# A change to a kernel

A Trainium2 kernel in raw Bass. Each change is traced through the code before it is run; then its result is given, and at the end why.

## The inputs

From the reference program:

~~~python
D_MODEL = 1024
BATCH = 1
SEQ = 256
DEPTH = 1
DEC_BATCH = 8
DEC_SEQ = 1
PAST_LEN = 2048
PAGE_SIZE = 128
CONV_DIM = D_MODEL
CONV_W = 3
HEAD_DIM = 64
N_HEADS = D_MODEL // HEAD_DIM
N_KV = max(N_HEADS // 8, 1)
GROUP = N_HEADS // N_KV
WINDOW = 128
ATTN_BLOCK = 128
ATTN_SCALE = HEAD_DIM ** -0.5
N_BUCKETS = 32
MAX_DISTANCE = 128
NEG_INF = -1e30
N_EXPERTS = 32
TOP_K = 4
D_EXPERT = D_MODEL
SWIGLU_ALPHA = 1.702
SWIGLU_LIMIT = 7.0
MOE_BLOCK = 128
EPS = 1e-5
IN_SPLITS = (CONV_DIM, CONV_DIM, CONV_DIM, N_HEADS * HEAD_DIM, N_KV * HEAD_DIM, N_KV * HEAD_DIM, D_MODEL, D_MODEL)
IN_DIM = sum(IN_SPLITS)
kernel_name = 'hybrid_shortconv_swa_moe_step'
_drawn_inputs = setup_inputs
def setup_inputs(seed: int = 0) -> dict:
    key = jax.random.key(seed)
    ks = jax.random.split(key, 24)
    def nrm(k, shape, s):
        return jax.random.normal(k, shape, jnp.float32) * s
    win_buf = min(WINDOW, PAST_LEN)
    return {
        'x_prompt': nrm(ks[0], (BATCH, SEQ, D_MODEL), 1.0),
        'x_sample': nrm(ks[1], (DEC_BATCH, DEC_SEQ, D_MODEL), 1.0),
        'state_conv': nrm(ks[2], (DEPTH, DEC_BATCH, CONV_W - 1, CONV_DIM), 1.0),
        'cache_k_win': nrm(ks[3], (DEPTH, DEC_BATCH, win_buf, N_KV, HEAD_DIM), 1.0),
        'cache_v_win': nrm(ks[4], (DEPTH, DEC_BATCH, win_buf, N_KV, HEAD_DIM), 1.0),
        'rel_bias': nrm(ks[5], (N_BUCKETS, N_HEADS), 0.5),
        'attn_norm_w': 1.0 + nrm(ks[6], (DEPTH, D_MODEL), 0.01),
        'w_in': nrm(ks[7], (DEPTH, D_MODEL, IN_DIM), D_MODEL ** -0.5),
        'conv_w': nrm(ks[8], (DEPTH, CONV_W, CONV_DIM), CONV_W ** -0.5),
        'q_norm_w': 1.0 + nrm(ks[9], (DEPTH, HEAD_DIM), 0.01),
        'k_norm_w': 1.0 + nrm(ks[10], (DEPTH, HEAD_DIM), 0.01),
        'sinks': nrm(ks[11], (DEPTH, N_HEADS), 0.5),
        'w_out': nrm(ks[12], (DEPTH, D_MODEL, D_MODEL), D_MODEL ** -0.5),
        'ffn_norm_w': 1.0 + nrm(ks[13], (DEPTH, D_MODEL), 0.01),
        'w_router': nrm(ks[14], (DEPTH, D_MODEL, N_EXPERTS), D_MODEL ** -0.5),
        'b_router': nrm(ks[15], (DEPTH, N_EXPERTS), 0.01),
        'w_up': nrm(ks[16], (DEPTH, N_EXPERTS, D_MODEL, 2 * D_EXPERT), D_MODEL ** -0.5),
        'b_up': nrm(ks[17], (DEPTH, N_EXPERTS, 2 * D_EXPERT), 0.01),
        'w_down': nrm(ks[18], (DEPTH, N_EXPERTS, D_EXPERT, D_MODEL), D_EXPERT ** -0.5),
        'b_down': nrm(ks[19], (DEPTH, N_EXPERTS, D_MODEL), 0.01),
    }
def setup_inputs(seed=0):
    import zlib
    import numpy as np
    out = dict(_drawn_inputs(seed))
    spreads = {}
    factors = {'q_norm_w': 8.0,
     'k_norm_w': 4.485,
     'sinks': 41.36,
     'b_up': 8.0,
     'b_down': 8.0,
     'b_router': 2.928}
    for name, (base, spread) in spreads.items():
        noise = np.random.default_rng([zlib.crc32(name.encode()), seed]).standard_normal(out[name].shape)
        drawn = base * np.exp(spread * noise) if base else spread * noise
        out[name] = __import__('jax').numpy.asarray(drawn.astype(out[name].dtype))
    for name, factor in factors.items():
        out[name] = (out[name] * factor).astype(out[name].dtype)
    return out
~~~

## The kernel

This version passes the check below. Parts that the changes do not touch are left out, as marked.

~~~python
from contextlib import ExitStack
import numpy as np
import concourse.bass as bass
from concourse import mybir
from concourse.alu_op_type import AluOpType as ALU
F32 = mybir.dt.float32
BF16 = mybir.dt.bfloat16
I32 = mybir.dt.int32
ACT = mybir.ActivationFunctionType
AX = mybir.AxisListType
D = 1024
SEQ, DEC = 256, 8
NT = SEQ + DEC
KT = D // 128
HD, NKV, GROUP = 64, 2, 8
# ... lines 16 to 18 left out
NE, TOPK = 32, 4
FF = 1024
EPS = 1e-5
NEG = -1e30
ALPHA, LIMIT = 1.702, 7.0
TOK = [(0, 128), (128, 128), (256, DEC)]
CAP = 64
PASSES = -(-NT // CAP)
PAIRS = NE // 2
SLOTS = 6
SLOT = 4096
W_IN_CHUNKS, W_OUT_CHUNKS = 13, 2
FIRST_CHUNKS = W_IN_CHUNKS + W_OUT_CHUNKS
ROWS = 4
UP_CHUNKS, DOWN_CHUNKS = 4, 2
# ... lines 34 to 45 left out
PAIR1_FREED = HALF_FREED + len(FIRST_PLACE)
LOOP_FREED = PAIR1_FREED + 2 * PAIR_CHUNKS - PAIR_CHUNKS
# ... lines 48 to 54 stand in the diff
def constants():
    c = np.zeros((128, C_N), np.float32)
    p = np.arange(128)
    c[:, C_ID:C_ID + 128] = np.eye(128)
# ... lines 59 to 72 left out
def tile_list():
# ... lines 74 to 76 left out
    for c, (kind, half) in enumerate(groups):
# ... lines 78 to 80 left out
CHUNK_COL = {"q": QC, "cg": CG, "xin": XIN, "bg": BG, "gc": GC, "ga": GA}
UNITS = [(0, 0), (1, 0), (0, 4), (1, 4)]
# ... lines 83 to 93 stand in the diff
    after[6].append(("sample_table", 0))
    after[8].append(("cache_cols", 0))
    after[9].append(("cache_cols", 1))
    for u in range(len(UNITS)):
        n = 13 + 7 * u
        for d, what in ((0, "scores"), (1, "bias"), (2, "exp"), (3, "norm"), (5, "turn"), (6, "values")):
            after[n + d].append((what, u))
    for n, what, part in ((15, "s_scores", 0), (16, "s_bias", 0), (18, "s_norm", 0),
                          (21, "s_turn", 0), (24, "s_values", 0), (31, "s_values", 1)):
        after[n].append((what, part))
    after[34].append(("conv_rows", 0))
# ... lines 105 to 117 stand in the diff
          ("part", (3, 6)), ("count", 0), ("part", (6, KT)), ("out", (1, 1)), ("ahead", 1), ("x_cols", 4),
          ("rms", 1), ("logits", 1), ("gather", 1), ("count", 1)]
FILLS_OF = {"tile": 0, "square_in": 0, "split": 0, "qknorm": 0, "scores": 0, "bias": 0, "exp": 0, "norm": 0, "turn": 0, "s_norm": 0, "out": 0, "rms": 0,
            "s_split": 0, "part": 0, "ahead": 0, "gather": 0, "s_scores": 2}
FILL, _n = {}, 0
for _s in STEPS + BRANCH + [("x_turn", n) for n in range(4)]:
    _n += FILLS_OF.get(_s[0], 1)
    FILL[_s] = _n
# ... lines 126 to 132 left out
HN_HALVES = [(0, 0), (1, 0), (0, 1), (1, 1)]
BY_ACT = ("cg", "gc", "ga")
# ... lines 135 to 141 stand in the diff
    def next(self):
        self.n = self.n + 1
        return self.n
def build(nc, x_prompt, x_sample, state_conv, cache_k, cache_v, rel_bias, attn_norm_w, w_in, conv_w, q_norm_w,
          k_norm_w, sinks, w_out, ffn_norm_w, w_router, b_router, w_up, b_up, w_down, b_down, consts,
          y_prompt, y_sample, conv_prompt, k_prompt, v_prompt, conv_sample, k_sample, v_sample):
    with ExitStack() as ctx:
        def sb(name, shape, dt=F32):
            return ctx.enter_context(nc.sbuf_tensor(name, shape, dt))
        def sem(name):
            return ctx.enter_context(nc.semaphore(name))
        ring = sb("ring", [128, SLOTS, SLOT])
        x = sb("x", [128, 3, D])
        hn = sb("hn", [128, 3, D])
        cst = sb("cst", [128, C_N])
        rows = sb("rows", [128, 128])
        cols = sb("cols", [128, V_N])
# ... lines 159 to 171 left out
        tmp = sb("tmp", [128, 2, NT])
        rt = sb("rt", [128, NT])
        stat = sb("stat", [128, 64])
# ... lines 175 to 185 left out
        hT = one.take(KT * NT).rearrange("p (k n) -> p k n", k=KT)
        yc = one.take(KT * NT).rearrange("p (k n) -> p k n", k=KT)
        ya = one.take(KT * NT).rearrange("p (k n) -> p k n", k=KT)
        cx = one.take(KT * (NT + 2)).rearrange("p (k n) -> p k n", k=KT)
# ... lines 190 to 195 stand in the diff
        hn_flat = hn[:].rearrange("p m d -> p (m d)")
        k_cache = ya.rearrange("p k n -> p (k n)")[:, 0:1024].rearrange("p (b f) -> p b f", b=DEC)
# ... lines 198 to 267 left out
        zeros = table.rearrange("p h s -> p (h s)")[:, 0:256].bitcast(BF16)
        rev_sb = prob.rearrange("p h s -> p (h s)")[0:NH, 0:3 * WIN]
        rev_down = prob.rearrange("p h s -> p (h s)")[0:NH, 3 * WIN:4 * WIN]
        ident = cst[:, C_ID:C_ID + 128]
        pA = ctx.enter_context(nc.psum_tensor("pA", [128, 2048], F32))
        pB = ctx.enter_context(nc.psum_tensor("pB", [128, 2, 512], F32))
# ... lines 274 to 281 stand in the diff
        sink_loaded = sem("sink_loaded")
        ring_full = [sem(f"ring_full{s}") for s in range(SLOTS)]
# ... lines 284 to 290 left out
        misc_full = sem("misc_full")
        misc_free = sem("misc_free")
        tile_full = sem("tile_full")
        tile_free_dve = sem("tile_free_dve")
        tile_free_act = sem("tile_free_act")
        warm_ready = sem("warm_ready")
        cleared = sem("cleared")
        norm_sq = sem("norm_sq")
# ... lines 299 to 307 stand in the diff
        sink_col_loaded = sem("sink_col_loaded")
        sq_ready = sem("sq_ready")
# ... lines 310 to 372 left out
        def first_xs(n):
            return pB[:, n, 0:256] if n < 2 else pA[:, 512 * n:512 * n + 256]
        block = ctx.enter_context(nc.Block())
# ... lines 376 to 400 stand in the diff
                    parts = w_in_chunk(c)
                else:
                    n = c - W_IN_CHUNKS
                    wo = w_out[:, 512 * n:512 * n + 512].rearrange("(t p) n -> p t n", p=128)
                    dst = ring[:, place(c), :].rearrange("p (t n) -> p t n", t=KT)
                    parts = [(dst[:, t:t + 4], wo[:, t:t + 4]) for t in (0, 4)]
                for dst, src in parts:
                    sp.dma_start(dst, src).then_inc(ring_full[place(c)], 16)
            up = w_up.rearrange("(i e) (q p r) n -> e q i p (r n)", e=2, p=128, r=ROWS)
            down = w_down.rearrange("(i e) (p r) n -> e i p (r n)", e=2, p=128)
            def rows_of(b, i):
                src = up[b // 2, b % 2, bass.ds(i, 1)] if b < UP_CHUNKS else down[b - UP_CHUNKS, bass.ds(i, 1)]
                return src.rearrange("a p n -> (a p) n")
            def whole(b, i, turn):
                u = UNIT[turn % UNITS_KEPT]
                sp.dma_start(unit(u), rows_of(b, i)).then_inc(unit_full[u], 16)
            def half(b, i, turn, h):
                u = UNIT[turn % UNITS_KEPT]
                f = slice(SLOT * h, SLOT * h + SLOT)
                sp.dma_start(unit(u)[:, f], rows_of(b, i)[:, f]).then_inc((unit_half, unit_full)[h][u], 16)
            def pair(pairs2, odd, i):
                for b in range(PAIR_CHUNKS):
                    turn = (ODD if odd else EVEN) + b
                    sp.wait_ge(ring_free, 2 * PAIR_CHUNKS * pairs2 + (LOOP_FREED + turn - UNITS_KEPT + 1))
# ... lines 425 to 491 left out
            sp.wait_ge(final_stored, 16 * 8)
            with sp.If(over > 0):
# ... lines 494 to 498 left out
                sp.wait_ge(final_stored, 16 * 16)
        @block.gpsimd
        def _(pool):
            pool.dma_start(conv_row[0:2 * DEC, :],
                           state_conv.rearrange("b j d -> (b j) d")).then_inc(state_loaded, 16)
            pool.wait_ge(misc_free, FILL["bias_table", 0])
# ... lines 505 to 511 left out
            def load_table(t0):
                for kv in range(NKV):
                    h0 = kv * GROUP + t0
# ... lines 515 to 521 stand in the diff
                           cache_k[:, 1:WIN].rearrange("b s h d -> b (s h d)")).then_inc(stored, 16)
            pool.dma_start(v_sample[0, :, 0:WIN - 1].rearrange("b s h d -> b (s h d)"),
                           cache_v[:, 1:WIN].rearrange("b s h d -> b (s h d)")).then_inc(stored, 16)
            pool.wait_ge(misc_free, FILL["v_rows", 0])
# ... lines 526 to 529 left out
            pool.wait_ge(misc_free, FILL["k_rows", 0])
# ... lines 531 to 534 left out
            pool.wait_ge(misc_free, FILL["conv_rows", 1])
            pool.dma_start(conv_prompt[0, 0], conv_row[0:2, :]).then_inc(stored, 16)
            pool.dma_start(conv_sample[0, :, 1, :], conv_row[2:2 + DEC, :]).then_inc(stored, 16)
            pool.wait_ge(misc_free, FILL["values", 3])
            for src, raw, loaded in ((b_up, raw_up, bias_loaded[0]), (b_down, raw_down, bias_loaded[1])):
                for j in range(3):
                    pool.dma_start(raw[32 * j:32 * j + 32], src).then_inc(loaded, 16)
# ... lines 542 to 567 stand in the diff
                              bass.AP(sinks.tensor, sinks.offset + kv * GROUP, [[0, 128], [1, GROUP]])).then_inc(sink_loaded, 16)
            sigs = 0
            for what, a in STEPS:
                if what == "square_in":
                    act.wait_ge(tile_free_dve, 1 if a == 0 else a + 2)
                    if a >= 2:
                        act.wait_ge(misc_free, FILL["square", a - 2])
                    src = kT if a == 0 else qT[:, a - 1, :]
                    nc.scalar.activation(tmp[:, a % 2, :], src, ACT.Square).then_inc(sq_ready, 1)
                elif what == "qknorm":
                    act.wait_ge(misc_free, FILL["square", a])
                    nc.scalar.activation(rt[:], rt[:], ACT.Sqrt).then_inc(rt_out, 1)
                elif what == "tile":
                    kind, _, _, t = TILES[a]
                    if kind == "cg":
                        act.wait_ge(tile_full, a + 1)
                        nc.scalar.activation(cx[:, t, 2:], pB[:, a % 2, 0:NT], ACT.Copy).then_inc(tile_free_act, 1)
                    elif kind in ("gc", "ga"):
# ... lines 586 to 588 left out
                        else:
                            act.wait_ge(misc_free, FILL["square", 8])
# ... lines 591 to 600 left out
                elif what == "turn":
# ... lines 602 to 605 left out
                    for b in range(blocks):
                        ins = nc.scalar.activation(probT[:, b].rearrange("p h q -> p (h q)"),
                                                   pA[:, b * 1024:(b + 1) * 1024], ACT.Copy)
                    ins.then_inc(probT_ready, 1)
                elif what == "split":
# ... lines 611 to 618 left out
                    for j in range(a // 2, 3):
                        rows_ = slice(32 * j, 32 * j + 32)
                        ins = nc.scalar.activation(parts[rows_, :], raw[rows_], ACT.Copy)
                    ins.then_inc(bias_cast, 1)
# ... lines 623 to 627 left out
            for what, a in BRANCH:
                if what == "out":
                    a, half = a
                    r = TOK[a][1]
                    for h in ((0, 1) if a == 2 else (half,)):
                        halves += 1
                        act.wait_ge(x_added, halves)
                        f = slice(512 * h, 512 * h + 512)
                        ins = nc.scalar.activation(hn[0:r, a, f], x[0:r, a, f], ACT.Square,
                                                   accum_out=stat[0:r, 2 * a + h:2 * a + h + 1])
                    if h == 1:
                        ins.then_inc(norm_sq, 1)
# ... lines 640 to 646 stand in the diff
                                         scale=stat[0:r, 12 + a:13 + a]).then_inc(hn_ready, 1)
            for n, a in enumerate((2, 0, 1)):
                r = TOK[a][1]
# ... lines 650 to 652 left out
            for n in (1, 3):
                act.wait_ge(first_full, n + 1)
                f = slice(256 * n, 256 * n + 256)
                nc.scalar.activation(xrow[:, f], first_xs(n), ACT.Copy).then_inc(first_rows_act, 1)
            def hn_split(n):
                m, h = HN_HALVES[n]
                src = hn[:, m, 512 * h:512 * h + 512]
                if n:
                    act.wait_ge(hn_parts, n)
                nc.scalar.activation(hn_two[:, 0], src, ACT.Copy).then_inc(hn_high, 1)
                act.wait_ge(hn_rest, n + 1)
                nc.scalar.activation(hn_two[:, 1], src, ACT.Copy).then_inc(hn_mid, 1)
                act.wait_ge(hn_low_ready, n + 1)
                nc.scalar.activation(src.bitcast(BF16), hn_two.rearrange("p c d -> p (c d)"), ACT.Copy).then_inc(hn_parts, 1)
# ... lines 667 to 716 left out
        def _(dve):
            V = nc.vector
            step = Count(dve_step)
            def link(ins):
                ins.then_inc(dve_step, 1)
                dve.wait_ge(dve_step, step.next())
            misc = Count(misc_full)
            def misc_bank():
                n = misc.next()
                dve.wait_ge(misc_full, n)
                return pM[:, (n - 1) % 2, :]
            V.memset(zeros, 0.0).then_inc(warm_ready, 1)
            V.memset(stat[:], 0.0)
            V.memset(cx[:, :, 0:2], 0.0)
            for t in (lg, mask, t32, gate):
# ... lines 732 to 781 stand in the diff
                    elif kind == "xin":
                        dve.wait_ge(tile_full, a + 1)
                        dve.wait_ge(tile_free_act, ACT_TILES[a])
                        V.tensor_tensor(cx[:, t, 2:], src, cx[:, t, 2:], ALU.mult).then_inc(tile_free_dve, 1)
                        dve.wait_ge(tile_free_dve, DVE_TILES[a] + 1)
# ... lines 787 to 796 left out
                    elif kind == "bg":
                        dve.wait_ge(tile_full, a + 1)
                        V.tensor_tensor(yc[:, t, :], src, yc[:, t, :], ALU.mult).then_inc(tile_free_dve, 1)
                    elif kind == "gc":
                        dve.wait_ge(tile_free_act, ACT_TILES[a] + 1)
                        dve.wait_ge(tile_free_dve, DVE_TILES[a])
                        V.tensor_tensor(yc[:, t, :], tmp[:, freed % 2, :], yc[:, t, :], ALU.mult).then_inc(sig_used, 1)
# ... lines 804 to 817 left out
                elif what == "qknorm":
                    dve.wait_ge(rt_out, a + 1)
                    link(V.reciprocal(rt[:], rt[:]))
                    dst, w = (kT, V_KN) if a == 0 else (qT[:, a - 1, :], V_QN)
                    ins = V.scalar_tensor_tensor(out=dst, in0=dst, scalar=cols[:, w:w + 1], in1=rt[:],
                                                 op0=ALU.mult, op1=ALU.mult)
                    if a == 0:
                        link(ins)
                        ins = V.tensor_copy(kR[:], kT[:, 0:SEQ][:, ::-1])
# ... lines 827 to 851 left out
                elif what == "bias":
                    q, t0 = UNITS[a]
# ... lines 854 to 858 left out
                    for kv in range(NKV):
                        ins = V.scalar_tensor_tensor(
# ... lines 861 to 874 left out
                elif what == "norm":
# ... lines 876 to 879 left out
                    for h in range(8):
                        ins = V.tensor_scalar(prob[:, h, 0:keys], prob[:, h, 0:keys], stat[:, 40 + h:41 + h], None,
                                              ALU.mult)
                    ins.then_inc(prob_ready, 1)
                elif what == "values":
                    q, t0 = UNITS[a]
                    b = misc_bank()
                    dst = ya[:].rearrange("p (kv j) n -> p kv j n", kv=NKV)
# ... lines 888 to 914 left out
                elif what == "split" and a < SPLITS - 2:
                    raw, parts = ((raw_up, bias_up), (raw_down, bias_down))[a % 2]
                    dve.wait_ge(bias_cast, a + 1)
                    for j in range(a // 2 + 1, 3):
                        rows_ = slice(32 * j, 32 * j + 32)
                        ins = V.tensor_tensor(raw[rows_], raw[rows_], parts[rows_, :], ALU.subtract)
# ... lines 921 to 926 left out
            for k in range(KT):
                ins = V.tensor_scalar(w_router_sb[:, k, :], w_router_sb[:, k, :],
# ... lines 929 to 938 left out
            for what, a in BRANCH:
                if what == "out":
                    a, half = a
                    r = TOK[a][1]
                    for h in ((0, 1) if a == 2 else (half,)):
                        xs = x[0:r, a, 512 * h:512 * h + 512]
                        if a < 2:
# ... lines 946 to 948 left out
                            V.tensor_tensor(xs, pA[:, o:o + 512], xs, ALU.add).then_inc(x_added, 1)
# ... lines 950 to 953 left out
                        for j in range(4):
                            ins = V.tensor_tensor(xs, pB[32 * j:32 * j + DEC, h, :], xs, ALU.add)
                            if j < 3:
                                link(ins)
                        ins.then_inc(x_added, 1)
# ... lines 959 to 972 stand in the diff
                    dve.wait_ge(stored, 16 * 8)
                    dve.wait_ge(hn_ready, 1)
                    h_s, r_s, p_s = hn[0:DEC, 2, :], s_rest[0:DEC], s_part[0:DEC]
                    link(V.tensor_copy(xs_row, x[0:DEC, 2, :]))
                    link(V.tensor_copy(s_parts[0:DEC], h_s))
# ... lines 978 to 983 left out
                elif what == "count":
# ... lines 985 to 988 left out
                    V.scalar_tensor_tensor(out=t32[:, a, :], in0=b[:, 0:NE], scalar=1.0, in1=mask[:, a, :],
                                           op0=ALU.add, op1=ALU.mult).then_inc(misc_free, 1)
                    dve.wait_ge(misc_free, misc.n)
                    if a == 0:
                        place = t32[:, 0, 0:2].unsqueeze(2).to_broadcast([128, 2, CAP])
                        V.tensor_tensor(pick[:, 0], cst[:, C_IOTA + 1:C_IOTA + 1 + CAP].unsqueeze(1)
                                        .to_broadcast([128, 2, CAP]), place, ALU.is_equal).then_inc(first_pick, 1)
                        for j in range(3):
                            ins = V.tensor_scalar(s_pos[32 * j:32 * j + DEC, 0:NE], t32[0:DEC, 2, :], -1.0, None, ALU.add)
# ... lines 998 to 1065 left out
            def pair(g, i, kind):
# ... lines 1067 to 1069 left out
                def link(ins):
                    nonlocal n
                    n += 1
                    ins.then_inc(dve_step, 1)
                    dve.wait_ge(dve_step, LINKS * g + (step0 + n))
# ... lines 1075 to 1096 left out
                def add(k, m, h):
# ... lines 1098 to 1124 left out
                def hn_split(n):
                    m, h = HN_HALVES[n]
                    src = hn[:, m, 512 * h:512 * h + 512]
# ... lines 1128 to 1205 left out
            with dve.If(over > 0):
                dve.wait_ge(final_stored, 16 * 8)
                for k in range(REGATHER):
                    dve.wait_ge(misc_full, MAIN_FILLS + k + 1)
# ... lines 1210 to 1214 left out
        def _(pe):
            fills = Count(misc_full)
            def misc_bank():
                if fills.n >= 2:
                    pe.wait_ge(misc_free, fills.n - 1)
                return pM[:, (fills.next() - 1) % 2, :]
            def matmul(out, w, m, start=True, stop=True):
                return pe.matmul(out, w, m, start=start, stop=stop, skip_group_check=True)
            def tr(out, src):
                return pe.transpose(out, src, ident[0:src.shape[0], 0:src.shape[0]])
            def columns(n, src, b):
                m, k0, nk = COLS[n]
                r = TOK[m][1]
                mms = [tr(b[:, r * k:r * k + r], src[0:r, m, 128 * (k0 + k):128 * (k0 + k) + 128]) for k in range(nk)]
                mms[-1].then_inc(misc_full, 1)
                return mms[0]
            def keep_busy(w, m, n):
# ... lines 1232 to 1256 stand in the diff
                        else:
# ... lines 1258 to 1266 stand in the diff
                            if k == 0 and j == 0:
                                mm.then_inc(ring_free, 1)
                            continue
                        w = ring[:, place(c), :].rearrange("p (k h n) -> p k h n", k=KT, h=2)
                        for h in range(2):
                            mm = matmul(pB[HD * h:HD * h + HD, a % 2, 0:NT], w[:, k, h, HD * j:HD * j + HD],
                                        hT[:, k, :], start=(k == 0), stop=(k == KT - 1))
                            if k == 0 and j == 0 and h == 0:
                                mm.then_inc(ring_free, 1)
# ... lines 1276 to 1281 stand in the diff
                    b = misc_bank()
                    pe.wait_ge(v_turned, 1)
                    for m in range(2):
                        tr(b[:, 128 * m:128 * m + 128], vR[:, 128 * m:128 * m + 128])
                    tr(b[0:DEC, 256:384], vT[:, SEQ:NT])
                    tr(b[:, 384:512], vT[:, 128:256]).then_inc(misc_full, 1)
                elif what == "k_rows":
# ... lines 1289 to 1291 left out
                    tr(b[0:DEC, 128:256], kT[:, 256:NT]).then_inc(misc_full, 1)
                elif what == "state_cols":
# ... lines 1294 to 1297 left out
                    mm.then_inc(misc_full, 1)
                elif what == "sample_table":
                    b = misc_bank()
                    pe.wait_ge(misc_free, FILL["bias_table", 0])
# ... lines 1302 to 1311 left out
                elif what == "scores":
                    q, t0 = UNITS[a]
# ... lines 1314 to 1324 left out
                elif what == "turn":
                    q, t0 = UNITS[a]
# ... lines 1327 to 1332 left out
                elif what == "values":
                    q, t0 = UNITS[a]
# ... lines 1335 to 1381 left out
            def out_part(a, n, k0, k1):
                w = ring[:, place(W_IN_CHUNKS + n), :].rearrange("p (k n) -> p k n", k=KT)
                t0, r = TOK[a]
# ... lines 1385 to 1395 left out
            for what, a in BRANCH:
                if what == "out":
                    a, n = a
                    t0, r = TOK[a]
# ... lines 1400 to 1436 left out
                elif what == "logits":
                    b = misc_bank()
                    t0, r = TOK[a]
# ... lines 1440 to 1757 left out
def kernel(**inputs):
# ... lines 1759 to 1766 left out
        args.append(ap[0] if name in _BY_LAYER else ap)
    arrays["in_consts"] = constants()
    args.append(nc.dram_tensor("in_consts", (128, C_N), F32, kind="ExternalInput").ap())
    for n, shape in enumerate(_OUTS):
        args.append(nc.dram_tensor(f"out_{n}", shape, F32, kind="ExternalOutput").ap())
# ... lines 1772 to 1774 left out
~~~

## The check

Each version is built for the chip and then run in the instruction-level simulator with its race detector on. The run must end, and the outputs must be finite and agree with the reference within bounds. A version can fail by a data race, a semaphore race, a deadlock, NaN or inf, wrong values, a read of memory that it has not written, or a refusal by the build. The simulator fills memory that was never written with NaN and refuses most reads of bytes that still belong to an earlier tile. The race detector takes semaphore waits and drains, with what follows from them, as order. Queue order serves between TensorE's matmuls and transposes, except in the row-tile case below; on another engine it does not order a compute instruction's write after an earlier compute instruction's read, whatever the distance. It also counts as data races, when nothing orders them, two engines on one PSUM bank and 32-partition quadrant, reads included; two matmuls from different row tiles of one tiling mode into one bank and quadrant; and two Pool instructions in which different Q7 cores both read or both write the same 16 partitions, the cores being counted from each operand's start partition. A wait on an engine's compute instruction covers its earlier compute instructions. Most reads of SBUF or PSUM bytes last written under another tensor's name are refused, padding included.

## Change 1, to the kernel above

~~~diff
--- before.py
+++ after.py
@@ -48,7 +48,7 @@
 def place(c):
     return (c + 3) % SLOTS
 def filled(c):
-    return 32 * sum(n % SLOTS == c % SLOTS for n in range(c + 1))
+    return sum(32 * (n > 0) for n in range(c + 1) if n % SLOTS == c % SLOTS)
 XIN, BG, CG, QC, KC_, VC_, GC, GA = 0, 1024, 2048, 3072, 4096, 4224, 4352, 5376
 C_ID, C_IOTA, C_SEL, C_BLK, C_TRI, C_ONE, C_BUCKET, C_HEAD, C_N = 0, 128, 193, 227, 355, 483, 611, 739, 867
 V_ANORM, V_FNORM, V_CONV, V_QN, V_KN, V_N = 0, 8, 16, 40, 41, 42
@@ -83,11 +83,15 @@
 SPLITS = 6
 def plan():
     after = {n: [] for n in range(len(TILES))}
+    after[0].append(("rstd", 0))
+    after[1].append(("vectors", 0))
     for j in range(9):
         n = 0 if j == 0 else j + 1
         after[n].append(("square_in", j))
-        after[n + 1].append(("square", j))
-        after[n + 2].append(("qknorm", j))
+        after[n + 1 + (j == 0)].append(("square", j))
+        after[n + 2 + (j == 0)].append(("qknorm", j))
+        if j == 0:
+            after[2].append(("bias_table", 0))
     after[3].append(("v_rows", 0))
     after[4].append(("k_rows", 0))
     after[5].append(("state_cols", 0))
@@ -105,13 +109,14 @@
     after[36].append(("conv_rows", 1))
     for n in range(SPLITS):
         after[42 + n].append(("split", n))
-    steps = [("vectors", 0)] + [("h_cols", n) for n in (1, 2, 3, 4, 0)] + [("bias_table", 0)]
+    steps = [("anorm", 0), ("s_cols", 0)]
     for n in range(len(TILES)):
         steps.append(("tile", n))
         steps += after[n]
     return steps
 STEPS = plan()
-COLS_FIRST = next(a for what, a in STEPS if what == "h_cols")
+TURNS = [(0, 0), (1, 0), (0, 1), (1, 1)]
+RAW_TILES = 2
 COLS = [(2, 0, 8), (0, 0, 4), (0, 4, 4), (1, 0, 4), (1, 4, 4)]
 BRANCH = [("out", (2, 0)), ("out", (0, 0)), ("x_cols", 0), ("rms", 2), ("out", (0, 1)), ("x_cols", 1), ("logits", 2),
           ("s_split", 0), ("out", (1, 0)), ("x_cols", 2), ("rms", 0), ("part", (0, 3)), ("x_cols", 3), ("logits", 0),
@@ -135,7 +140,7 @@
 ACT_TILES = [sum(t[0] in BY_ACT for t in TILES[:n]) for n in range(len(TILES) + 1)]
 DVE_TILES = [sum(t[0] not in BY_ACT for t in TILES[:n]) for n in range(len(TILES) + 1)]
 XIN_END = [18, 34]
-VECS = 5
+VECS = 4
 class Count:
     def __init__(self, sem, base=0):
         self.sem, self.n = sem, base
@@ -190,6 +195,8 @@
         kT = one.take(NT)
         vT = one.take(NT)
         qT = one.take(KT * NT).rearrange("p (k n) -> p k n", k=KT)
+        xw = qT
+        rstd = tmp[:, 1, :]
         table = one.take(2048).rearrange("p (h s) -> p h s", h=8)
         prob = one.take(2048).rearrange("p (h s) -> p h s", h=8)
         probT = one.take(2048).rearrange("p (b h q) -> p b h q", b=2, h=8)
@@ -274,8 +281,13 @@
         pM = ctx.enter_context(nc.psum_tensor("pM", [128, 2, 512], F32))
         early_sig = pM[:, (PRE_FILLS + 1) % 2, :]
         rev_dram = nc.dram_tensor("rev_scratch", (NH, 3 * WIN), F32, kind="Internal")
-        x_loaded = [sem(f"x_loaded{m}") for m in range(3)]
+        x_loaded = [[sem(f"x_loaded{m}{h}") for h in range(2)] for m in range(2)]
+        x_sample_loaded = sem("x_sample_loaded")
+        ident_loaded = sem("ident_loaded")
         consts_loaded = sem("consts_loaded")
+        anorm_loaded = sem("anorm_loaded")
+        kv_loaded = [sem("kv_loaded0"), sem("kv_loaded1")]
+        q_half_loaded = sem("q_half_loaded")
         vecs_loaded = sem("vecs_loaded")
         rb_loaded = sem("rb_loaded")
         fnorm_loaded = sem("fnorm_loaded")
@@ -299,9 +311,10 @@
         norm_in = sem("norm_in")
         norm_rt = sem("norm_rt")
         norm_inv = sem("norm_inv")
+        x_halves = sem("x_halves")
+        raw_dve = sem("raw_dve")
+        raw_act = sem("raw_act")
         h_ready = sem("h_ready")
-        h1_ready = sem("h1_ready")
-        h2_ready = sem("h2_ready")
         x_added = sem("x_added")
         rms_ready = sem("rms_ready")
         hn_ready = sem("hn_ready")
@@ -376,25 +389,34 @@
         def w_in_chunk(c):
             w = w_in.rearrange("(k p) n -> p k n", p=128)
             if c == 0:
-                return [(ring[:, place(0), 0:2048].rearrange("p (k h n) -> p k h n", k=KT, h=2)[:, :, h],
-                         w[:, :, KC_ + 128 * h:KC_ + 128 * h + 128]) for h in range(2)]
+                dst = ring[:, place(0), 0:2048].rearrange("p (k n) -> p k n", k=KT)
+                return [(dst[:, k:k + 4], w[:, k:k + 4, KC_:KC_ + 256]) for k in (0, 4)]
             kind, _, _, t = TILES[2 + 4 * (c - 1)]
             if kind == "q":
                 col = QC + t * HD
                 dst = ring[:, place(c), :].rearrange("p (k h n) -> p k h n", k=KT, h=2)
+                if c == 1:
+                    return [(dst[:, k:k + 4, h], w[:, k:k + 4, col + 512 * h:col + 512 * h + 256])
+                            for k in (0, 4) for h in range(2)]
                 return [(dst[:, :, h], w[:, :, col + 512 * h:col + 512 * h + 256]) for h in range(2)]
             col = CHUNK_COL[kind] + t * 128
             dst = ring[:, place(c), :].rearrange("p (k n) -> p k n", k=KT)
             return [(dst[:, k:k + 4], w[:, k:k + 4, col:col + 512]) for k in (0, 4)]
         @block.sync
         def _(sp):
-            sp.dma_start(x[:, 0, :], x_prompt[0, 0:128, :]).then_inc(x_loaded[0], 16)
-            sp.dma_start(x[0:DEC, 2, :], x_sample.rearrange("b t d -> (b t) d")).then_inc(x_loaded[2], 16)
+            sp.dma_start(x[:, 0, 0:512], x_prompt[0, 0:128, 0:512]).then_inc(x_loaded[0][0], 16)
+            sp.dma_start(x[0:DEC, 2, :], x_sample.rearrange("b t d -> (b t) d")).then_inc(x_sample_loaded, 16)
+            sp.dma_start(x[:, 0, 512:D], x_prompt[0, 0:128, 512:D]).then_inc(x_loaded[0][1], 16)
+            for n, (dst, src) in enumerate(w_in_chunk(0)):
+                sp.dma_start(dst, src).then_inc(kv_loaded[n], 16)
             for row, src in ((V_QN, q_norm_w), (V_KN, k_norm_w)):
                 sp.dma_start(rows[row:row + 1, :].rearrange("a (h d) -> a h d", h=2),
                              bass.AP(src.tensor, src.offset, [[0, 1], [0, 2], [1, HD]])).then_inc(vecs_loaded, 16)
             sp.dma_start(rb[:], rel_bias).then_inc(rb_loaded, 16)
-            for c in range(FIRST_CHUNKS):
+            for n, (dst, src) in enumerate(w_in_chunk(1)):
+                sp.dma_start(dst, src).then_inc((q_half_loaded, ring_full[place(1)])[n // 2], 16)
+            sp.dma_start(cst[:, C_ID + 128:], consts[:, C_ID + 128:]).then_inc(consts_loaded, 16)
+            for c in range(2, FIRST_CHUNKS):
                 if c >= SLOTS:
                     sp.wait_ge(ring_free, c - SLOTS + 1)
                 if c < W_IN_CHUNKS:
@@ -515,7 +537,7 @@
                     src = bass.AP(rev_dram, h0 * 3 * WIN, [[1, 128], [3 * WIN, 4], [1, 2 * WIN]])
                     pool.dma_start(table[:, 4 * kv:4 * kv + 4, :], src).then_inc(table_loaded, 16)
             load_table(0)
-            pool.wait_ge(misc_free, FILL["h_cols", 0])
+            pool.wait_ge(norm_in, 1)
             pool.dma_start(v_cache, cache_v.rearrange("b s h d -> s b (h d)")).then_inc(v_cache_loaded, 16)
             pool.dma_start(conv_sample[0, :, 0, :], state_conv[:, 1, :]).then_inc(stored, 16)
             pool.dma_start(k_sample[0, :, 0:WIN - 1].rearrange("b s h d -> b (s h d)"),
@@ -542,26 +564,32 @@
             pool.wait_ge(stored, 16 * 8)
         @block.scalar
         def _(act):
-            act.dma_start(x[:, 1, :], x_prompt[0, 128:256, :]).then_inc(x_loaded[1], 16)
-            act.dma_start(rows[V_ANORM:V_ANORM + KT, :], attn_norm_w.rearrange("(k p) -> k p", p=128)).then_inc(vecs_loaded, 16)
+            act.dma_start(x[:, 1, 0:512], x_prompt[0, 128:256, 0:512]).then_inc(x_loaded[1][0], 16)
+            act.dma_start(ident, consts[:, C_ID:C_ID + 128]).then_inc(ident_loaded, 16)
+            act.dma_start(rows[V_ANORM:V_ANORM + KT, :], attn_norm_w.rearrange("(k p) -> k p", p=128)).then_inc(anorm_loaded, 16)
+            act.dma_start(x[:, 1, 512:D], x_prompt[0, 128:256, 512:D]).then_inc(x_loaded[1][1], 16)
             act.dma_start(rows[V_FNORM:V_FNORM + KT, :], ffn_norm_w.rearrange("(k p) -> k p", p=128)).then_inc(vecs_loaded, 16)
             act.dma_start(rows[V_CONV:V_CONV + 3 * KT, :], conv_w.rearrange("j (k p) -> (j k) p", p=128)).then_inc(vecs_loaded, 16)
-            act.dma_start(cst[:], consts).then_inc(consts_loaded, 16)
             act.wait_ge(cleared, 1)
             nc.scalar.activation(stat[:, 63:64], stat[:, 62:63], ACT.Sqrt)
-            act.wait_ge(x_loaded[0], 16)
-            nc.scalar.activation(hn[:, 0, :], x[:, 0, :], ACT.Square, accum_out=stat[:, 0:1]).then_inc(norm_sq, 1)
+            act.wait_ge(x_loaded[1][0], 16)
+            nc.scalar.activation(hn[:, 1, 0:512], x[:, 1, 0:512], ACT.Square, accum_out=stat[:, 1:2])
+            act.wait_ge(x_sample_loaded, 16)
+            nc.scalar.activation(hn[0:DEC, 2, :], x[0:DEC, 2, :], ACT.Square, accum_out=stat[0:DEC, 2:3])
+            def raw_columns(h):
+                act.wait_ge(x_halves, 2 * h + 2)
+                for k in range(4):
+                    o = 1024 + 512 * h + 128 * k
+                    ins = nc.scalar.activation(xw[:, 4 * h + k, 128:256], pA[:, o:o + 128], ACT.Copy,
+                                               scale=cols[:, V_ANORM + 4 * h + k:V_ANORM + 4 * h + k + 1])
+                ins.then_inc(raw_act, 1)
+            act.wait_ge(misc_free, FILL["anorm", 0])
+            raw_columns(0)
+            raw_columns(1)
+            act.wait_ge(x_loaded[1][1], 16)
+            nc.scalar.activation(hn[:, 1, 512:D], x[:, 1, 512:D], ACT.Square, accum_out=stat[:, 4:5]).then_inc(norm_sq, 1)
             act.wait_ge(norm_in, 1)
-            nc.scalar.activation(stat[:, 4:6], stat[:, 4:6], ACT.Sqrt).then_inc(norm_rt, 1)
-            act.wait_ge(norm_inv, 1)
-            nc.scalar.activation(hn[:, 1, :], x[:, 1, :], ACT.Copy, scale=stat[:, 9:10]).then_inc(h1_ready, 1)
-            act.wait_ge(x_loaded[2], 16)
-            nc.scalar.activation(hn[0:DEC, 2, :], x[0:DEC, 2, :], ACT.Square,
-                                 accum_out=stat[0:DEC, 2:3]).then_inc(norm_sq, 1)
-            act.wait_ge(norm_in, 2)
-            nc.scalar.activation(stat[0:DEC, 6:7], stat[0:DEC, 6:7], ACT.Sqrt).then_inc(norm_rt, 1)
-            act.wait_ge(norm_inv, 2)
-            nc.scalar.activation(hn[0:DEC, 2, :], x[0:DEC, 2, :], ACT.Copy, scale=stat[0:DEC, 10:11]).then_inc(h2_ready, 1)
+            nc.scalar.activation(stat[:, 8:11], stat[:, 8:11], ACT.Sqrt).then_inc(norm_rt, 1)
             act.dma_start(sink_col[:], sinks.rearrange("(h a) -> h a", a=1)).then_inc(sink_col_loaded, 16)
             for kv in range(NKV):
                 act.dma_start(sink[:, kv, :],
@@ -640,7 +668,7 @@
                 elif what == "rms":
                     r = TOK[a][1]
                     norms += 1
-                    act.wait_ge(norm_in, 2 + norms)
+                    act.wait_ge(norm_in, 1 + norms)
                     nc.scalar.activation(stat[0:r, 8 + a:9 + a], stat[0:r, 8 + a:9 + a], ACT.Sqrt).then_inc(norm_rt, 1)
                     act.wait_ge(rms_ready, norms)
                     nc.scalar.activation(hn[0:r, a, :], x[0:r, a, :], ACT.Copy,
@@ -732,50 +760,62 @@
                 V.memset(t[:], 0.0)
             link(V.memset(rev_sb, NEG))
             V.memset(flag_f32[:], 0.0).then_inc(cleared, 1)
-            dve.wait_ge(x_loaded[1], 16)
-            link(V.scalar_tensor_tensor(out=hn[:, 1, :], in0=x[:, 1, :], scalar=1.0, in1=x[:, 1, :],
-                                        op0=ALU.mult, op1=ALU.mult, accum_out=stat[:, 1:2]))
-            dve.wait_ge(norm_sq, 1)
-            V.tensor_scalar(stat[:, 4:6], stat[:, 0:2], 1.0 / D, EPS, ALU.mult, ALU.add).then_inc(norm_in, 1)
-            dve.wait_ge(norm_rt, 1)
-            V.reciprocal(stat[:, 8:10], stat[:, 4:6]).then_inc(norm_inv, 1)
-            dve.wait_ge(norm_inv, 1)
-            V.tensor_scalar(hn[:, 0, :], x[:, 0, :], stat[:, 8:9], None, ALU.mult).then_inc(h_ready, 1)
-            def columns(n, scale):
+            def columns(n):
                 m, k0, nk = COLS[n]
                 t0, r = TOK[m]
                 src = misc_bank()[:, 0:nk * r].rearrange("p (k n) -> p k n", k=nk)
-                dst = hT[:, k0:k0 + nk, t0:t0 + r]
-                if scale is None:
-                    return V.tensor_copy(dst, src)
-                return V.tensor_tensor(dst, src, cols[:, scale + k0:scale + k0 + nk].unsqueeze(2)
-                                       .to_broadcast([128, nk, r]), ALU.mult)
+                return V.tensor_copy(hT[:, k0:k0 + nk, t0:t0 + r], src)
+            def weighted(k0, nk, t0, r, src):
+                return V.tensor_tensor(xw[:, k0:k0 + nk, t0:t0 + r], src.rearrange("p (k n) -> p k n", k=nk),
+                                       cols[:, V_ANORM + k0:V_ANORM + k0 + nk].unsqueeze(2).to_broadcast([128, nk, r]),
+                                       ALU.mult)
+            def squared(h):
+                f = slice(512 * h, 512 * h + 512)
+                dve.wait_ge(x_loaded[0][h], 16)
+                return V.scalar_tensor_tensor(out=hn[:, 0, f], in0=x[:, 0, f], scalar=1.0, in1=x[:, 0, f],
+                                              op0=ALU.mult, op1=ALU.mult, accum_out=stat[:, 3 * h:3 * h + 1])
             freed = 0
             for what, a in STEPS:
-                if what == "vectors":
-                    V.tensor_copy(cols[:], misc_bank()[:, 0:V_N]).then_inc(misc_free, 1)
+                if what == "anorm":
+                    V.tensor_copy(cols[:, V_ANORM:V_ANORM + KT], misc_bank()[:, 0:KT]).then_inc(misc_free, 1)
+                    dve.wait_ge(misc_free, FILL["anorm", 0])
+                elif what == "s_cols":
+                    weighted(0, KT, SEQ, DEC, misc_bank()[:, 0:KT * DEC]).then_inc(misc_free, 1)
+                    squared(0)
+                    dve.wait_ge(x_halves, 1)
+                    weighted(0, 4, 0, 128, pA[:, 0:512]).then_inc(raw_dve, 1)
+                    ins = squared(1)
+                    dve.wait_ge(x_halves, 3)
+                    weighted(4, 4, 0, 128, pA[:, 512:1024]).then_inc(raw_dve, 1)
+                    dve.wait_ge(raw_dve, 2)
+                    dve.wait_ge(norm_sq, 1)
+                    link(V.tensor_tensor(stat[:, 8:11], stat[:, 0:3], stat[:, 3:6], ALU.add))
+                    V.tensor_scalar(stat[:, 8:11], stat[:, 8:11], 1.0 / D, EPS, ALU.mult, ALU.add).then_inc(norm_in, 1)
+                    dve.wait_ge(norm_rt, 1)
+                    V.reciprocal(stat[:, 12:15], stat[:, 8:11]).then_inc(norm_inv, 1)
+                elif what == "vectors":
+                    V.tensor_copy(cols[:, V_FNORM:], misc_bank()[:, V_FNORM:V_N]).then_inc(misc_free, 1)
+                    dve.wait_ge(misc_free, FILL["vectors", 0])
                 elif what == "bias_table":
                     b = misc_bank()
                     link(V.tensor_copy(rev_sb[:, WIN - 1:2 * WIN - 1], b[0:NH, 0:128]))
                     V.tensor_copy(rev_down, rev_sb[:, 2 * WIN - 2:WIN - 2:-1]).then_inc(misc_free, 1)
-                elif what == "h_cols":
-                    if a == COLS_FIRST:
-                        dve.wait_ge(misc_free, 1)
-                    columns(a, V_ANORM).then_inc(misc_free, 1)
-                    if a == 2:
-                        dve.wait_ge(norm_sq, 2)
-                        V.tensor_scalar(stat[0:DEC, 6:7], stat[0:DEC, 2:3], 1.0 / D, EPS, ALU.mult,
-                                        ALU.add).then_inc(norm_in, 1)
-                    elif a == 3:
-                        dve.wait_ge(norm_rt, 2)
-                        V.reciprocal(stat[0:DEC, 10:11], stat[0:DEC, 6:7]).then_inc(norm_inv, 1)
                 elif what == "tile":
                     kind, _, _, t = TILES[a]
                     src = pB[:, a % 2, 0:NT]
+                    if a == 0:
+                        V.tensor_copy(rstd, misc_bank()[:, 0:NT]).then_inc(misc_free, 1)
+                        dve.wait_ge(misc_free, FILL["rstd", 0])
                     if kind in ("k", "q", "v"):
                         dve.wait_ge(tile_full, a + 1)
                         dst = {"k": kT, "v": vT, "q": qT[:, t, :]}[kind]
-                        V.tensor_copy(dst, src).then_inc(tile_free_dve, 1)
+                        if a < RAW_TILES:
+                            V.tensor_tensor(dst, src, rstd, ALU.mult).then_inc(tile_free_dve, 1)
+                        else:
+                            V.tensor_copy(dst, src).then_inc(tile_free_dve, 1)
+                        if a == 0:
+                            for k in range(KT):
+                                V.tensor_tensor(hT[:, k, :], xw[:, k, :], rstd, ALU.mult).then_inc(h_ready, 1)
                         if kind == "v":
                             dve.wait_ge(tile_free_dve, DVE_TILES[a] + 1)
                             V.tensor_copy(vR, vT[:, 0:SEQ][:, ::-1]).then_inc(v_turned, 1)
@@ -959,14 +999,14 @@
                 elif what == "rms":
                     r = TOK[a][1]
                     norms += 1
-                    dve.wait_ge(norm_sq, 2 + norms)
+                    dve.wait_ge(norm_sq, 1 + norms)
                     s1 = stat[0:r, 2 * a + 1:2 * a + 2]
                     link(V.tensor_tensor(s1, s1, stat[0:r, 2 * a:2 * a + 1], ALU.add))
                     V.tensor_scalar(stat[0:r, 8 + a:9 + a], s1, 1.0 / D, EPS, ALU.mult, ALU.add).then_inc(norm_in, 1)
-                    dve.wait_ge(norm_rt, 2 + norms)
+                    dve.wait_ge(norm_rt, 1 + norms)
                     V.reciprocal(stat[0:r, 12 + a:13 + a], stat[0:r, 8 + a:9 + a]).then_inc(rms_ready, 1)
                 elif what == "x_cols":
-                    columns(a, None).then_inc(misc_free, 1)
+                    columns(a).then_inc(misc_free, 1)
                 elif what == "s_split":
                     V.memset(s_parts[0:96], 0.0)
                     link(V.memset(s_pos[0:96], -1.0))
@@ -1232,25 +1272,42 @@
                 for _ in range(n):
                     matmul(pB[:, 0, 0:m.shape[1]], w, m)
             pe.wait_ge(warm_ready, 1)
-            keep_busy(zeros[:, 0:128], zeros, 24)
-            pe.wait_ge(consts_loaded, 16)
-            pe.wait_ge(vecs_loaded, 16 * VECS)
+            keep_busy(zeros[:, 0:128], zeros, 12)
+            pe.wait_ge(ident_loaded, 16)
+            pe.wait_ge(anorm_loaded, 16)
             for what, a in STEPS:
-                if what == "vectors":
+                if what == "anorm":
+                    tr(misc_bank()[:, 0:KT], rows[V_ANORM:V_ANORM + KT, :]).then_inc(misc_full, 1)
+                elif what == "s_cols":
+                    b = misc_bank()
+                    pe.wait_ge(x_sample_loaded, 16)
+                    for k in range(KT):
+                        mm = tr(b[:, DEC * k:DEC * k + DEC], x[0:DEC, 2, 128 * k:128 * k + 128])
+                    mm.then_inc(misc_full, 1)
+                    for m, h in TURNS:
+                        pe.wait_ge(x_loaded[m][h], 16)
+                        for k in range(4 * h, 4 * h + 4):
+                            o = 1024 * m + 128 * k
+                            mm = tr(pA[:, o:o + 128], x[:, m, 128 * k:128 * k + 128])
+                        mm.then_inc(x_halves, 1)
+                elif what == "rstd":
+                    b = misc_bank()
+                    pe.wait_ge(norm_inv, 1)
+                    for m, (t0, r) in enumerate(TOK):
+                        mm = matmul(b[:, t0:t0 + r], stat[0:r, 12 + m:13 + m].to_broadcast([r, 128]), ident[0:r, 0:r])
+                    mm.then_inc(misc_full, 1)
+                elif what == "vectors":
+                    pe.wait_ge(vecs_loaded, 16 * VECS)
                     tr(misc_bank()[:, 0:V_N], rows[0:V_N, :]).then_inc(misc_full, 1)
                 elif what == "bias_table":
                     pe.wait_ge(rb_loaded, 16)
                     matmul(misc_bank()[0:NH, 0:128], rb[:], cst[0:NBUCKET, C_BUCKET:C_BUCKET + 128]).then_inc(misc_full, 1)
-                elif what == "h_cols":
-                    b = misc_bank()
-                    pe.wait_ge((h_ready, h1_ready, h2_ready)[COLS[a][0]], 1)
-                    columns(a, hn, b)
                 elif what == "tile":
                     kind, c, j, t = TILES[a]
-                    if j == 0:
+                    if j == 0 and c > 1:
                         pe.wait_ge(ring_full[place(c)], filled(c))
                     if a == 0:
-                        pe.wait_ge(misc_free, FILL["h_cols", 0])
+                        pe.wait_ge(misc_free, FILL["s_cols", 0])
                     if a >= 2:
                         if TILES[a - 2][0] in ("cg", "gc", "ga"):
                             pe.wait_ge(tile_free_act, ACT_TILES[a - 2] + 1)
@@ -1258,9 +1315,19 @@
                             pe.wait_ge(tile_free_dve, DVE_TILES[a - 2] + 1)
                     for k in range(KT):
                         if c == 0:
+                            if a == 0 and k % 4 == 0:
+                                pe.wait_ge(kv_loaded[k // 4], 16)
+                                pe.wait_ge(raw_dve, k // 4 + 1)
+                                pe.wait_ge(raw_act, k // 4 + 1)
                             w = ring[:, place(0), 0:2048].rearrange("p (k n) -> p k n", k=KT)[:, k, 128 * j:128 * j + 128]
-                            mm = matmul(pB[:, a % 2, 0:NT], w, hT[:, k, :], start=(k == 0), stop=(k == KT - 1))
+                            mm = matmul(pB[:, a % 2, 0:NT], w, xw[:, k, :], start=(k == 0), stop=(k == KT - 1))
                             continue
+                        if c == 1 and j == 0:
+                            pe.wait_ge(h_ready, k + 1)
+                            if k == 0:
+                                pe.wait_ge(q_half_loaded, 32)
+                            elif k == 4:
+                                pe.wait_ge(ring_full[place(1)], filled(1))
                         if kind != "q":
                             w = ring[:, place(c), :].rearrange("p (k n) -> p k n", k=KT)[:, k, 128 * j:128 * j + 128]
                             mm = matmul(pB[:, a % 2, 0:NT], w, hT[:, k, :], start=(k == 0), stop=(k == KT - 1))
@@ -1276,6 +1343,8 @@
                     mm.then_inc(tile_full, 1)
                 elif what == "square":
                     b = misc_bank()
+                    if a == 0:
+                        pe.wait_ge(consts_loaded, 16)
                     pe.wait_ge(sq_ready, a + 1)
                     matmul(b[:, 0:NT], cst[:, C_BLK:C_BLK + 128], tmp[:, a % 2, :]).then_inc(misc_full, 1)
                 elif what == "v_rows":
~~~

### Trace

1. Inventory, in diff order.
- `filled` drops chunk 0's 32.
- `plan` adds `rstd` and `vectors`, delays square/qknorm 0 and moves `bias_table`. `STEPS` begins anorm, s_cols; `VECS` is 4.
- `xw = qT` and `rstd = tmp[:, 1, :]` are aliases.
- Semaphores: x halves, ident, anorm, kv, q half, x_halves, raw_dve, raw_act; h1_ready and h2_ready go.
- SP/ACT DMAs are split. Pool's `v_cache` waits on norm_in.
- ACT squares x into hn, copies pA into xw, and takes Sqrt of stat 8:11. The rms counts drop by one.
- DVE makes xw, stat, rstd and hT. PE makes raw transposes into pA, the rstd broadcast, and K/V from xw.

2. Fill numbering. `FILLS_OF.get(_s[0], 1)` gives anorm 1, s_cols 2, rstd 3, vectors 4. `after[2]` receives square 0, then bias_table, then square_in 1, so square 0 is 5 and bias_table 6. PE produces in that order. DVE takes 1, 2, then fill 3 inside tile 0 (its `rstd` step has no branch), then 4. The consumer order agrees. The printed pre-fills go from 7 to 5, so pM parity is kept if `PRE_FILLS` is that count; its definition is left out, as is `MAIN_FILLS`.

3. Ring counts. Chunk 0 uses slot 3 and posts to kv_loaded, 16 each. Chunk 6, also slot 3, posts 32, and `filled(6)` = 0+32. Chunk 1, slot 4, has four parts: n//2 = 0,0,1,1 gives q_half_loaded 32 and ring_full[4] 32. `filled(1)`=32, `filled(7)`=64, `filled(13)`=96, each a full total. The part order is k=0 for both h, then k=4 for both h, matching PE's wait of 32 at k=0 and ring_full at k=4. Could chunk 7 fill ring_full[4] early? SP waits `ring_free` 2, given by chunk 2's first matmul, after PE's chunk 1 wait. Chunk 6 overwrites chunk 0 after ring_free 1, whose matmul completes after tiles 0 and 1. Chunk 0's layout k*256+n equals the old k,h,n layout, with V at KC_+128.

4. Constants. PE waits ident_loaded and anorm_loaded before the first transpose of `rows[0:8]` against `ident[0:8,0:8]`. The rest of cst is first needed at square 0 (`C_BLK`), where `consts_loaded` is awaited. Does bias_table read `C_BUCKET` sooner? It is fill 6, behind square 0. Vectors reads rows 0 to 41: four vecs DMAs (QN, KN, FNORM, CONV) total 64 = 16*4, and rows 0 to 7 came with anorm.

5. Columns. DVE writes cols 0:8 and waits misc_free 1; ACT waits the same. Vectors writes cols 8:42 and waits misc_free 4, ahead of qknorm 0, which reads V_KN.

6. Raw transposes. TURNS: (0,0) goes to pA bank 0, x_halves 1; (1,0) bank 2, 2; (0,1) bank 1, 3; (1,1) bank 3, 4. DVE waits 1 and 3 and reads banks 0 and 1. ACT waits 2 and 4 and reads 1024:1536 and 1536:2048. Each reader's bank is already finished and PE is writing only other banks, so no collision. Later pA writers on PE follow its waits for raw_dve 2 and raw_act 2 at k=4.

7. xw coverage. For tile 0, k=0..3 needs columns 0:128 (raw_dve 1), 128:256 (raw_act 1) and 256:264 (misc_free 2). k=4 waits 2 and 2. All 264 columns exist. kv_loaded[0] covers weight rows 0..3 and kv_loaded[1] rows 4..7.

8. Statistics. ACT writes stat 1, 2, 4 after `cleared`; DVE writes 0 and 3. Column 5 and stat[8:,2] are zero from the memset. Sums 0+3, 1+4, 2+5 are the right pairs. Are DVE's unlinked `squared` results visible? `dve.wait_ge(raw_dve, 2)` waits on an instruction after both, which covers them. ACT's three squares precede norm_sq 1, the last ACT instruction awaited. The add is linked; norm_in, norm_rt and norm_inv chain the rest. Sample rows 8 to 127 give 1/sqrt(EPS), finite and unused.

9. rstd matmul. Stationary [r,128] repeats stat across columns, moving is ident[0:r,0:r], so out[j,n] = stat[n], at t0 = 0, 128, 256, and 264 columns fill. K is 128, 128, 8, all starting at row 0, hence not different row tiles of one mode. Output is fp32 in one pM bank, and fill 3 waits misc_free 1. A zero-step SBUF read keeps dim 0 as partitions; the Trainium skill's SBUF page asks only that of dim 0. Whether the builder accepts it is not shown.

10. hT. DVE copies rstd out and waits misc_free 3. kT = pB * rstd after tile_full 1. The eight hT products read xw: DVE's part is covered by raw_dve, and ACT's by norm_sq, which follows raw_act on ACT. PE tile 2 waits h_ready 1..8 as k runs 0..7, and later tiles follow. One PSUM input per instruction.

11. Alias qT/xw. The first overwrite is DVE at tile 2, after tile_full 3. PE tiles 0 and 1 read xw earlier in its order, and PE's h_ready 8 wait precedes tile_full 3, so DVE's own reads are finished too. The write-after-read is ordered without relying on the DVE queue. Whether another name shares qT is in omitted lines; none printed does.

12. Alias tmp. square_in 0 writes tmp 0. square_in 1 writes tmp 1 after tile_free_dve 3, given by tile 2's copy, past the last rstd read at tile 1. square_in 2 waits square 0.

13. rt with the delayed pair. after[3] is qknorm 0, square 1. DVE might write rt in square 1 while qknorm 0 reads it. For a == 0 `link(ins)` waits on the reader, so that closes. The later pairs keep their old positions.

14. hn and Pool. The squares leave junk in hn. `v_cache` now starts at norm_in 1, which follows ACT's norm_sq and DVE's squares. No PE reader of hn remains in that phase, so the removed h_cols wait guarded nothing else printed.

15. Branch counts. norm_sq, norm_in and norm_rt each stand at 1 before BRANCH; both engines wait 1+norms, so the first rms waits 2. rms writes stat 12+a long after PE's rstd read, behind PE-signalled waits.

16. Cycle search. PE tile 0 needs raw_dve/raw_act 2; these need x_halves, issued before it. rstd needs norm_inv, which needs DVE and ACT work that never awaits tile 0. DVE tile 0 needs fill 3 before tile_full 1; PE supplies both without a DVE free beyond 2. No cycle.

17. Weighing. Nothing traced fails. The riskiest access is xw over qT, closed by PE's `pe.wait_ge(h_ready, k + 1)` before tile_full 3. The remaining doubt is an omitted alias or constant, or the broadcast stationary operand. The forecast is a pass.

Verdict before the run: it passes the check (chance of passing: 84 in 100).

### Result

The version passed the check. It also gave the right result on a Trainium2 chip.

## Why change 1 passed

A near version failed with a data race:

~~~text
RaceCondition: Single-core race (core 0)
READ(cst) without proper synchronization with prior op WRITE(cst) that updates consts_loaded to 16, but this READ only waited on consts_loaded >= 0. The prior op is SDMA packets on HWDGE queue of SP (qSPDynamicHW) engines 0,1,2,3,4,5,6,7,8,9,10,11,12,13,14,15 (#12 on engine 0).
Prior Instruction I-64 :  SP DMACopy out=[dt.float32@cst_set+128:[[867, 128], [1, 739]]] in=[dt.float32@in_consts_set+128:[[867, 128], [1, 739]]] queue=qSPDynamicHW mode=Copy oob_is_err=True cce_op=AluOpType.bypass single_packet=False ant_dge_precooked=True  update:S[consts_loaded]+=16
[cut]
~~~

From that version to this one:

~~~diff
--- before.py
+++ after.py
@@ -1302,5 +1302,4 @@
                 elif what == "bias_table":
                     pe.wait_ge(rb_loaded, 16)
-                    pe.wait_ge(consts_loaded, 16)
                     matmul(misc_bank()[0:NH, 0:128], rb[:], cst[0:NBUCKET, C_BUCKET:C_BUCKET + 128]).then_inc(misc_full, 1)
                 elif what == "tile":
@@ -1345,4 +1344,6 @@
                 elif what == "square":
                     b = misc_bank()
+                    if a == 0:
+                        pe.wait_ge(consts_loaded, 16)
                     pe.wait_ge(sq_ready, a + 1)
                     matmul(b[:, 0:NT], cst[:, C_BLK:C_BLK + 128], tmp[:, a % 2, :]).then_inc(misc_full, 1)
~~~

The riskiest change is the split load of `cst`. Columns from 128 on now arrive by a late SP DMA that raises `consts_loaded`, while PE starts its steps after `ident_loaded` and `anorm_loaded`, without `consts_loaded`.

PE's first use of the late part is square 0. `plan` appends `("square", 0)` to `after[2]` ahead of `("bias_table", 0)`, and square 0's matmul takes `cst[:, C_BLK:C_BLK + 128]`, columns 227 to 354. In this version `if a == 0:` / `pe.wait_ge(consts_loaded, 16)` stands before that matmul. PE runs in program order, so the wait also serves `C_BUCKET` in bias_table and later PE reads.

The near version had this wait only in bias_table, one fill too late. Its message names a READ of `cst` that waited on `consts_loaded >= 0`, against I-64, the SP copy of 739 columns from 128. The message does not print the reader; it is likely square 0's matmul. Moving the wait to square 0 closes the race.

The deciding rule is in the message and the DMA page: only the full semaphore count, here 16, shows a reader that a DMA's data has landed. The old kernel awaited `consts_loaded` before any step.

The trace in hindsight. The forecast was right. Step 4 decided it: it placed square 0 as the first PE need of `C_BLK`, with bias_table (fill 6) behind it, which is exactly the order that the near version missed. Step 17 ranked `xw` over `qT` as riskiest, while the near run failed on `cst`, already closed in step 4.

Steps 2, 11, 13 and 14 lean on left-out lines: `PRE_FILLS`, possible further aliases, the square step's write of `rt`, and where `v_cache` lies. The pass settles, for this build and run, the doubts left in steps 2, 9 and 17: fill parity, the `to_broadcast` stationary operand and hidden aliases broke nothing that the check sees. The chip result was also right.

To carry over. When one constants load is split into an early and a late part, list each engine's reads of the late part in actual step order and put the full-count wait before the first, rechecking this when steps are reordered.
